# A change to a kernel

A Trainium2 kernel in Tile. Each change is traced through the code before it is run; then its result is given, and at the end why.

## The inputs

From the reference program:

~~~python
D_MODEL = 1024
BATCH = 1
SEQ = 1024
DEPTH = 1
DEC_BATCH = 1
DEC_SEQ = 1024
PAST_LEN = 128
HEAD_DIM = 64
A_HEADS = 8
A_KV = 2
B_HEADS = 8
B_KV = 2
A_WIDTH = A_HEADS * HEAD_DIM
B_WIDTH = B_HEADS * HEAD_DIM
WINDOW = 128
BLOCK = 128
N_META = 16
GRID_W = 64
ROPE_THETA = 10000.0
LN_EPS = 1e-5
RMS_EPS = 1e-6
NEG_INF = -1e30
ALPHA = (2.0 * DEPTH) ** 0.25
BETA = (8.0 * DEPTH) ** -0.25
IN_SPLITS = (A_HEADS * HEAD_DIM, A_KV * HEAD_DIM, A_KV * HEAD_DIM, A_WIDTH,
             B_HEADS * HEAD_DIM, B_KV * HEAD_DIM, B_KV * HEAD_DIM, B_WIDTH,
             D_MODEL, D_MODEL)
D_IN = sum(IN_SPLITS)
kernel_name = "hybrid_window_axial_gqa_encoder"
_drawn_inputs = setup_inputs
def setup_inputs(seed: int = 0) -> dict:
    key = jax.random.key(seed)
    ks = jax.random.split(key, 13)
    f32 = jnp.float32
    return {
        "x_prompt": jax.random.normal(ks[0], (BATCH, SEQ, D_MODEL), f32),
        "x_sample": jax.random.normal(ks[1], (DEC_BATCH, DEC_SEQ, D_MODEL), f32),
        "meta_tokens": jax.random.normal(ks[2], (N_META, D_MODEL), f32),
        "w_in": jax.random.normal(ks[3], (DEPTH, D_MODEL, D_IN), f32) * D_MODEL ** -0.5,
        "attn_a_sink": jax.random.normal(ks[4], (DEPTH, A_HEADS), f32) * 0.5,
        "q_norm_b": 1.0 + 0.02 * jax.random.normal(ks[5], (DEPTH, HEAD_DIM), f32),
        "k_norm_b": 1.0 + 0.02 * jax.random.normal(ks[6], (DEPTH, HEAD_DIM), f32),
        "w_branch_a": jax.random.normal(ks[7], (DEPTH, A_WIDTH, D_MODEL), f32) * (A_WIDTH ** -0.5 * BETA),
        "w_branch_b": jax.random.normal(ks[8], (DEPTH, B_WIDTH, D_MODEL), f32) * (B_WIDTH ** -0.5 * BETA),
        "w_out": jax.random.normal(ks[9], (DEPTH, D_MODEL, D_MODEL), f32) * (D_MODEL ** -0.5 * BETA),
        "ln_gain": 1.0 + 0.02 * jax.random.normal(ks[10], (DEPTH, D_MODEL), f32),
        "ln_bias": 0.02 * jax.random.normal(ks[11], (DEPTH, D_MODEL), f32),
    }
def setup_inputs(seed=0):
    import zlib
    import numpy as np
    out = dict(_drawn_inputs(seed))
    spreads = {}
    factors = {'meta_tokens': 8.0,
     'w_in': 4.794,
     'attn_a_sink': 8.0,
     'q_norm_b': 8.0,
     'k_norm_b': 8.0,
     'w_branch_a': 5.43,
     'w_branch_b': 8.0,
     'w_out': 4.8,
     'ln_gain': 2.919,
     'ln_bias': 2.83}
    for name, (base, spread) in spreads.items():
        noise = np.random.default_rng([zlib.crc32(name.encode()), seed]).standard_normal(out[name].shape)
        drawn = base * np.exp(spread * noise) if base else spread * noise
        out[name] = __import__('jax').numpy.asarray(drawn.astype(out[name].dtype))
    for name, factor in factors.items():
        out[name] = (out[name] * factor).astype(out[name].dtype)
    return out
~~~

## The kernel

This version passes the check below. Parts that the changes do not touch are left out, as marked.

~~~python
from contextlib import ExitStack
import heapq
import math
import re
from types import SimpleNamespace
import numpy as np
import concourse.bass as bass
from concourse import mybir
from concourse._compat import with_exitstack
F32 = mybir.dt.float32
F32R = mybir.dt.float32r
BF16 = mybir.dt.bfloat16
# ... lines 13 to 15 left out
AX = mybir.AxisListType
PSUM = bass.MemoryType.PSUM
DRAM = bass.MemoryType.DRAM
P = 128
D = 1024
S = 1024
NT = S // P
KT = D // P
HD = 64
NH = 8
# ... lines 26 to 36 stand in the diff
    "act": {"pe": 0.28, "act": 0.13, "dve": 0.15, "pool": 0.18, "dma": 0.18},
    "dve": {"pe": 0.26, "act": 0.13, "dve": 0.13, "pool": 0.16, "dma": 0.15},
    "pool": {"pe": 0.15, "act": 0.08, "dve": 0.09, "pool": 0.1, "dma": 0.15},
}
# ... lines 41 to 55 stand in the diff
COL = {"qa": 0, "ka": 512, "za": 768, "qb": 1280, "kb": 1792, "zb": 2048, "ga": 2560, "gb": 3584}
def constants():
    def table(pos, dim):
        inv = (np.float32(10000.0) ** (-np.arange(0, dim, 2, dtype=np.float32) / np.float32(dim))).astype(np.float32)
        ang = pos.astype(np.float32)[:, None] * inv[None]
        return np.cos(ang), np.sin(ang)
    def ta(pos):
        c, s = table(pos, 64)
        return np.stack([np.concatenate([c, c], 1), np.concatenate([-s, s], 1)], 1)
    def tb(row, col):
        cr, sr = table(row, 32)
        cc, sc = table(col, 32)
        return np.stack([np.concatenate([cr, cr, cc, cc], 1), np.concatenate([-sr, sr, -sc, sc], 1)], 1)
    tok = np.arange(S)
    meta = np.arange(NM)
    tiles = lambda t: np.ascontiguousarray(t.reshape(NT, P, 2, HD).transpose(1, 0, 2, 3)).astype(np.float32)
    c = {}
    c["rope_a"] = tiles(ta(tok + NM))
    c["rope_b"] = tiles(tb(tok // 64, tok % 64))
    c["rope_ma"] = ta(meta).astype(np.float32)
    c["rope_mb"] = tb(meta - NM, meta - NM).astype(np.float32)
# ... lines 77 to 89 stand in the diff
    def __init__(self, buf, shape, dims, box, steps=()):
        self.buf, self.shape, self.dims, self.box, self.steps = buf, tuple(shape), dims, box, steps
    def _with(self, shape, dims, box, *step):
        return View(self.buf, shape, dims, box, self.steps + (step,))
    def __getitem__(self, idx):
        full = idx if isinstance(idx, tuple) else (idx,)
        full += (slice(None),) * (len(self.shape) - len(full))
        shape, dims, box = [], [], list(self.box)
        for i, n, r in zip(full, self.shape, self.dims):
            one = not isinstance(i, slice)
            l, h, _ = (i, i + 1, 1) if one else i.indices(n)
            if r is not None:
                box[r] = (box[r][0] + l, box[r][0] + h)
            if not one:
                shape.append(h - l)
                dims.append(r)
        return self._with(shape, dims, box, "__getitem__", (idx,), {})
    def rearrange(self, pattern, **sizes):
        left, right = (re.findall(r"\([^)]*\)|\S+", side) for side in pattern.split("->"))
        size, dim = dict(sizes), {}
        for group, n, r in zip(left, self.shape, self.dims):
            names = group.strip("()").split()
            known = [size[k] for k in names if k in size]
            for k in names:
                size.setdefault(k, n // math.prod(known))
                dim[k] = r if len(names) == 1 else None
        groups = [g.strip("()").split() for g in right]
        return self._with([math.prod(size[k] for k in g) for g in groups],
                          [dim[g[0]] if len(g) == 1 else None for g in groups], self.box, "rearrange", (pattern,), sizes)
    def bitcast(self, dtype):
        return self._with(self.shape, self.dims, self.box, "bitcast", (dtype,), {})
    def unsqueeze(self, i):
        put = lambda t, v: (*t[:i], v, *t[i:])
        return self._with(put(self.shape, 1), put(self.dims, None), self.box, "unsqueeze", (i,), {})
    def to_broadcast(self, shape):
        return self._with(shape, [None] * len(shape), self.box, "to_broadcast", (shape,), {})
# ... lines 126 to 132 left out
        self.make, self.space, self.real, self.uses, self.before, self.ring = make, space, None, [], (), None
# ... lines 134 to 140 left out
        self.plan, self.real, self.id = plan, real, name
    def __getattr__(self, name):
        return lambda *a, **k: self.plan.record(self, name, a, k)
class Plan:
# ... lines 145 to 150 left out
    def tile(self, pool, shape, dtype, tag=None, name=None, bufs=1, space="sbuf"):
        name = name or tag
        buf = Buf(lambda: pool.tile(shape, dtype, name=name, **({"tag": tag, "bufs": bufs} if tag else {})), space)
        if tag is None:
            buf.real = buf.make()
        else:
            ring = buf.ring = self.rings.setdefault((id(pool), tag), [])
            buf.tag = tag
            ring.append(buf)
            for o in ring[-1 - bufs:-bufs]:
                o.over = True
            buf.before = [u[0] for o in ring[-1 - bufs:-bufs] + ring[-2 - bufs:-1 - bufs] for u in o.uses]
        return View(buf, shape, range(len(shape)), [(0, n) for n in shape])
    def record(self, eng, name, a, k):
# ... lines 165 to 170 left out
        for v in views:
            assert not v.buf.over, "the slot of a tile is given away before its last use"
            w = any(v is o for o in outs)
            bank = v.buf.space == "psum"
# ... lines 175 to 203 left out
    def issue(self):
# ... lines 205 to 217 left out
        for _ in self.ops:
            t, e = min((self.free[e] if ready[e] else max(self.free[e], wait[e][0][0]), e)
                       for e in self.free if ready[e] or wait[e])
            while wait[e] and wait[e][0][0] <= t:
# ... lines 222 to 247 left out
def encoder(ctx, tc, d, out):
# ... lines 249 to 251 left out
    dma = nc.sync.dma_start
    act = nc.scalar.activation
    tt = nc.vector.tensor_tensor
    ptt = nc.gpsimd.tensor_tensor
    mm = nc.tensor.matmul
    def pool(name, bufs, stack=ctx, space="sbuf", **k):
# ... lines 258 to 263 left out
    dram = pool("scratch", 1, space="dram")
    wp = pool("w", 1)
    xp = pool("x", 2)
# ... lines 267 to 271 left out
    ysc = [[dram.tile([P, 4, P], F32, name=f"ysc{b}_{i}") for i in range(2 * NT)] for b in range(2)]
# ... lines 273 to 276 left out
    def bank(tag, bufs, n=512):
        return ps_b.tile([P, n], F32, tag=tag, bufs=bufs)
    def rsqrt_steps(pool, x, n, rows, tag):
        y = pool.tile([P, n], F32, tag=tag + "y", name=tag + "y")[:rows]
        a = pool.tile([P, n], F32, tag=tag + "a", name=tag + "a")[:rows]
        ts, stt = nc.vector.tensor_scalar, nc.vector.scalar_tensor_tensor
# ... lines 283 to 303 left out
    def weight(pool, src, kt, tag, sub=None):
        cols = src.shape[1]
        hi = pool.tile([P, kt, cols], F32R, tag=tag + "h")
        lo = pool.tile([P, kt, cols], F32R, tag=tag + "l")
# ... lines 308 to 313 left out
        return (hi, lo), [lambda k=k, o=o: piece(k, o) for o in range(0, cols, n) for k in range(kt)]
# ... lines 315 to 319 left out
    def x_tile():
        return [xp.tile([P, KT, P], F32R, tag="x" + e) for e in "hl"]
    def load_x(src, x=None, k0=0, sub=None):
        hi, lo = x = x or x_tile()
        for k in range(0, src.shape[1], 4):
            f = xp.tile([P, 4, P], F32, tag="xf", bufs=XF)
# ... lines 326 to 345 left out
    def rope(pool, b, src, tab, nh, rows, tags):
        t1, t2, o = (pool.tile([P, nh, HD], F32, tag=tag, name="rope_" + tag, bufs=n)[:rows] for tag, n in tags)
        C, Sn = tab
        tt(out=t1, in0=src, in1=C.unsqueeze(1).to_broadcast([rows, nh, HD]), op=ALU.mult)
        nb, w = (1, 32) if b == 0 else (2, 16)
        s4 = src.rearrange("p h (b s w) -> p h b s w", b=nb, s=2)
        o4 = t2.rearrange("p h (b s w) -> p h b s w", b=nb, s=2)
# ... lines 353 to 358 left out
        def finish(rstd=None):
            if rstd is None:
                ptt(out=o, in0=t1, in1=t2, op=ALU.add)
            else:
                tt(out=o, in0=t1, in1=rstd.unsqueeze(2).to_broadcast([rows, nh, HD]), op=ALU.mult)
            return o
        return finish
    def rms_steps(pool, src, nh, rows, tag):
        sq = pool.tile([P, nh, HD], F32, tag=tag + "s", name=tag + "sq", bufs=1)[:rows]
        act(sq, src, AF.Square)
        ms = pool.tile([P, nh], F32, tag=tag + "ms", name=tag + "ms")[:rows]
        rstd, steps = rsqrt_steps(pool, ms, nh, rows, tag)
        steps = [lambda: nc.vector.reduce_sum(out=ms, in_=sq, axis=AX.X),
                 lambda: nc.vector.tensor_scalar(out=ms, in0=ms, scalar1=1.0 / HD, scalar2=1e-6, op0=ALU.mult, op1=ALU.add)] + steps
# ... lines 373 to 375 left out
    def gates(x, i, c, w, bank_, pool_, tag=("sg", 2), later=None):
        pg = bank(*bank_)
        project(pg, x, w, KT, 0, 512)
        sg = pool_.tile([P, 512], F32, tag=tag[0], name="sg", bufs=tag[1])
        def store(src=sg):
            act(sg, src, AF.Sigmoid)
            dma(gsc[i][c], sg)
        if later is None:
            store(pg)
        else:
            act(sg, pg, AF.Copy)
            later.append(store)
    GATE = [COL[n] + h for h in (0, 512) for n in ("ga", "gb")]
    ac_ctx, first = ExitStack(), ExitStack()
    ac = pool("ac", 1, ac_ctx)
    ws = pool("ws", 1, first)
    wk = pool("wk1", 2, first)
    stage = lambda: wk.tile([P, 512], F32, tag="wf", bufs=WF1)
# ... lines 394 to 400 left out
    ident = load(const, "ident", [P, P], d["ident"])
    def rope_tile(b):
        return ac.tile([P, NT, 2, HD], F32, tag=f"rope{b}", bufs=1)
    def fold(o, src, g):
        rows, nt = src.shape[0], src.shape[1]
        ptt(out=o[:, :, 0], in0=src[:, :, 0], in1=g[:rows].unsqueeze(1).to_broadcast([rows, nt, HD]), op=ALU.mult)
        g4 = g[:rows].rearrange("p (b s w) -> p b s w", b=2, s=2)
        for t in range(nt):
            s4 = src[:, t, 1].rearrange("p (b s w) -> p b s w", b=2, s=2)
            o4 = o[:, t, 1].rearrange("p (b s w) -> p b s w", b=2, s=2)
            for s in range(2):
                ptt(out=o4[:, :, s], in0=s4[:, :, s], in1=g4[:, :, 1 - s], op=ALU.mult)
        return o
    gains = ac.tile([P, 2, HD], F32, name="gains")
    for i, n in enumerate(("qg", "kg")):
        dma(gains[:, i], d[n].to_broadcast([P, HD]))
    rope_a = rope_tile(0)
    dma(rope_a, d["rope_a"])
# ... lines 419 to 429 stand in the diff
        rstd, steps = rms_steps(wk, kps[1], NKV, rows, "rq")
        rotated = [rope(wk, b, kps[b], tabs[b], NKV, rows, (ROPE_TAGS, (("ra1", 1), ("ra2", 1), ("rao", 2)))[b]) for b in range(2)]
        act(vs[:, :, :, 0:64], vps, AF.Copy)
        tt(out=vs[:, :, :, 64:128], in0=vps, in1=vs[:, :, :, 0:64].bitcast(F32), op=ALU.subtract)
# ... lines 434 to 440 stand in the diff
        act(s1[up, :, 0], tr[up], AF.Copy)
        act(s1[up, :, 1], tr[dn], AF.Copy)
        act(s1[dn, :, 1], tr[dn], AF.Copy)
        tt(out=s1[dn, :, 0], in0=tr[up], in1=s1[up, :, 0].bitcast(F32), op=ALU.subtract)
        tt(out=s1[dn, :, 1], in0=tr[dn], in1=s1[dn, :, 1].bitcast(F32), op=ALU.subtract)
    def meta():
        xm = xp.tile([P, KT, NM], F32, tag="xf", name="xm", bufs=XF)
        dma(xm, d["metat"])
        rope_m = [load(ac, "rope_ma", [NM, 1, 2, HD], d["rope_ma"].unsqueeze(1)),
                  load(ac, "rope_mb", [NM, 1, 2, HD], d["rope_mb"].unsqueeze(1))]
        fold(rope_m[1], rope_m[1], gains[:, 1])
        xm_ = [wk.tile([P, KT, NM], F32R, tag="xm" + e, bufs=1) for e in "hl"]
        nc.vector.tensor_copy(xm_[0], xm)
        tt(out=xm_[1], in0=xm, in1=xm_[0].bitcast(F32), op=ALU.subtract)
        psm = misc()[:NM]
        project(psm, xm_, wkv, KT, 0, 512)
# ... lines 457 to 497 stand in the diff
    for i in range(2 * NT):
        g, t = i // NT, i % NT
        nx = x
        ps = misc()
        keep_x(x, i)
        project(ps, x, wkv, KT, 0, 512)
        if i + 1 < 2 * NT:
            nx = load_x(d["xt"][i + 1]) if i else x1
# ... lines 506 to 517 stand in the diff
        if i >= 2 * NT - 2:
            late.append(x)
        else:
            gates(x, i, 0, wg[0], ("pj", 1), wk)
        if i == 2:
            meta()
            attention_constants()
        if i == 4:
            w[0, 0] = load_weight(wp, w_in(COL["qa"]), KT, "w0")
        x = nx
    gates(late[0], 2 * NT - 2, 0, wg[0], ("pj", 1), wk)
    early = kept_x(0)
    gates(late[1], 2 * NT - 1, 0, wg[0], ("o", 1), wk)
    plan.issue()
    first.close()
# ... lines 533 to 562 stand in the diff
        ps = []
        def fetch():
            blk["x"] = early if (b, g, t) == (0, 0, 0) else kept_x(g * NT + t)
        def fill(which, i):
            if i == 0:
                ps.append(bank("o" if which and (b, g, t) == (0, 0, 0) else "pj", 1))
            xh, xl = blk["x"]
            wh, wl = w[b, which]
            mm(ps[-1], lhsT=xh[:, i], rhs=wh[:, i], start=i == 0, stop=False)
            mm(ps[-1], lhsT=xh[:, i], rhs=wl[:, i], start=False, stop=False)
            mm(ps[-1], lhsT=xl[:, i], rhs=wh[:, i], start=False, stop=i == KT - 1)
        def rotate():
            q3 = ps[0].rearrange("p (h e) -> p h e", h=NH)
            if b:
                blk["rstd"], blk["steps"] = rms_steps(wk, q3, NH, P, "rq")
            blk["rot"] = rope(wk, b, q3, (rqs[b][:, t, 0], rqs[b][:, t, 1]), NH, P, ROPE_TAGS)
        def rotated():
            blk["q"] = blk["rot"](blk.get("rstd")).rearrange("p h e -> p (h e)")
        def silu():
            z = blk["z"] = wk.tile([P, 512], F32, tag="z", name="z")
            act(z, ps[1], AF.Tanh, scale=0.5)
            nc.vector.scalar_tensor_tensor(out=z, in0=z, scalar=1.0, in1=ps[1], op0=ALU.add, op1=ALU.mult)
        at(t0 - 0.7 * ln, fetch, ("fetch", b))
        for k in range(KT):
            at(t0 + 0.5 + k * (ln * 0.7 - 0.5) / KT, lambda k=k: fill(0, k), ("fillq", b))
            at(t0 + ln + 0.2 + k * ln * 0.8 / KT, lambda k=k: fill(1, k), ("fillz", b))
        at(t0 + ln * 0.7 + 0.1, rotate, "rotate")
        if b:
            for i in range(13):
                at(t0 + ln * 0.7 + 1.0 + 0.35 * i, lambda i=i: blk["steps"][i](), ("rotated", b))
            at(t0 + ln * 0.7 + 6.0, rotated, ("rotated", b))
# ... lines 594 to 770 stand in the diff
    rqs = [rope_a, rope_bq]
    def weight_b(i, t0):
        c = COL[("qb", "zb")[i]]
        pieces = []
        def piece(k):
            if k == 0:
                w[1, i], pieces[:] = weight(wp, w_in(c), KT, f"w{i}", (None, ptt)[WSUB[i]])
# ... lines 778 to 789 stand in the diff
                if (b, g) == (0, 1) and t == NT - 2:
# ... lines 791 to 801 stand in the diff
        fn()
    plan.key = 1e6
    raw = []
    wg = [load_weight(wp, w_in(GATE[2 + i]), KT, f"w{i}", (None, ptt)[WSUB[2 + i]]) for i in range(2)]
    x = kept_x(0)
    for i in range(2 * NT):
        nx = kept_x(i + 1) if i + 1 < 2 * NT else None
        for c in range(2):
            if i <= GSPLIT:
                gates(x, i, 2 + c, wg[c], ("pj", 1), wk, (ROPE_TAGS + (("rqs", 1),))[2 * i + c], raw)
            else:
                gates(x, i, 2 + c, wg[c], ("st", 2), wk)
        x = nx
        if i == GSPLIT:
            plan.key = 2e6
            for store in raw:
                store()
            plan.issue()
            att.close()
            ac_ctx.close()
            wd = pool("wd", 1, reuse_waits="tile")
            wk = pool("wk3", 2, reuse_waits="tile")
            wb = [weight(wd, d[n], 4, n) for n in ("wba", "wbb")]
            lnp = [wk.tile([P, D], F32, name=n, bufs=1) for n in ("ln_gain", "ln_bias")]
            pieces = [p for _, ps in wb for p in ps]
            wb = [u for u, _ in wb]
        if i > GSPLIT:
            for p in pieces[:2]:
                p()
            pieces = pieces[2:]
    for p in pieces:
        p()
    wo = [load_weight(wp, d["w_out"][:, c * 512:(c + 1) * 512], KT, f"w{c}") for c in range(2)]
    for t, n in zip(lnp, ("ln_gain", "ln_bias")):
        dma(t, d[n].to_broadcast([P, D]))
    def load_y(i):
        y = x_tile()
        for b in range(2):
            load_x(ysc[b][i], y, 4 * b)
        sg = wk.tile([P, 4, 512], F32, tag="sg")
        for c in range(4):
            dma(sg[:, c], gsc[i][c])
        return y, sg
    nxt = load_y(0)
    for i in range(2 * NT):
# ... lines 847 to 854 stand in the diff
        for c in range(4):
            tt(out=sg[:, c], in0=us[c], in1=sg[:, c], op=ALU.mult)
        if i + 1 < 2 * NT:
            nxt = load_y(i + 1)
        dma(xr, d["xtok"][i * P:(i + 1) * P])
# ... lines 860 to 866 stand in the diff
            tr = tr.rearrange("p (c q) -> p c q", c=4)
            act(mh[:, r], tr, AF.Copy)
            tt(out=ml[:, r], in0=tr, in1=mh[:, r].bitcast(F32), op=ALU.subtract)
        stats = wk.tile([P, 2, 6], F32, tag="stats")
        for c in range(2):
            pw = misc()
            project(pw, (mh, ml), wo[c], KT, 0, 512)
            xc = xr[:, c * 512:(c + 1) * 512]
            nc.vector.scalar_tensor_tensor(out=xc, in0=xc, scalar=ALPHA, in1=pw, op0=ALU.mult, op1=ALU.add)
# ... lines 876 to 878 left out
        nc.vector.tensor_scalar(out=mv[:, 1:2], in0=mv[:, 1:2], scalar1=1e-5, scalar2=None, op0=ALU.add)
        stt = nc.vector.scalar_tensor_tensor
        stt(out=xr, in0=xr, scalar=mv[:, 0:1], in1=lnp[0], op0=ALU.subtract, op1=ALU.mult)
        rstd = rsqrt(wk, mv[:, 1:2], 1, P, "ln")
        for c in range(2):
            cs = slice(c * 512, (c + 1) * 512)
            stt(out=xr[:, cs], in0=xr[:, cs], scalar=rstd, in1=lnp[1][:, cs], op0=ALU.mult, op1=ALU.add)
            dma(out[i // NT][0, (i % NT) * P:(i % NT + 1) * P, cs], xr[:, cs])
    plan.issue()
_OUTS = [((1, 1024, 1024), "float32"), ((1, 1024, 1024), "float32")]
def kernel(**inputs):
# ... lines 890 to 893 left out
    a = {n: np.asarray(v) for n, v in inputs.items()}
    xs = np.concatenate([a["x_prompt"][0], a["x_sample"][0]], 0)
    arrs = {
        "xt": xs.reshape(2 * NT, P, KT, P).transpose(0, 3, 2, 1),
        "xtok": xs,
        "metat": a["meta_tokens"].reshape(NM, KT, P).transpose(2, 1, 0),
        "w_in": a["w_in"][0],
        "wkv": np.concatenate([a["w_in"][0][:, c:c + 256] for c in (COL["ka"], COL["kb"])], 1),
        "sink": a["attn_a_sink"],
# ... lines 903 to 913 left out
    for name, v in arrs.items():
        v = np.ascontiguousarray(v)
        arrays[f"in_{name}_dram"] = v
        args[name] = nc.dram_tensor(f"in_{name}_dram", v.shape, _mybir.dt.from_np(v.dtype), kind="ExternalInput").ap()
    outs = []
    for i, (shape, dtype) in enumerate(_OUTS):
        dt = _mybir.dt.from_np(np.dtype(dtype))
        outs.append(nc.dram_tensor(f"out_{i}_dram", shape, dt, kind="ExternalOutput").ap())
# ... lines 922 to 925 left out
~~~

## The check

Each version is built for the chip and then run in the instruction-level simulator with its race detector on. The run must end, and the outputs must be finite and agree with the reference within bounds. A version can fail by a data race, a semaphore race, a deadlock, NaN or inf, wrong values, a read of memory that it has not written, or a refusal by the build. The simulator fills memory that was never written with NaN and refuses most reads of bytes that still belong to an earlier tile. Tile gives a tile its slot at its first write; tiles of one tag take their slots in the order in which the code first writes them, while other ready work may be reordered; a deadlock over slots is found when the kernel is built.

## Change 1, to the kernel above

~~~diff
--- before.py
+++ after.py
@@ -26,11 +26,8 @@
 NKV = 2
 G = 4
 NM = 16
-CK = 512
-NC = S // CK
-CT = CK // P
 XF = 3
-WF, WF1 = 3, 8
+WF1 = 8
 GSPLIT = 1
 DELAY = {
     "pe": {"pe": 0.0, "act": 0.2, "dve": 0.2, "pool": 0.22, "dma": 0.2},
@@ -41,15 +38,17 @@
 TABLES = {AF.Exp: "exp", AF.Tanh: "exp", AF.Sigmoid: "sigmoid"}
 TABLE_LOAD = 1.28
 DMA_ISSUE, DMA_START, DMA_DONE = 0.475, 1.1, 0.9
-PB = (4, 3, 3)
+PB = (7, 3, 3)
+KB = 5
+BC, BR = 348, 116
+NB = 3
 OFF = (3, 3)
 ROPE_TAGS = (("rq1", 1), ("rq2", 1), ("rqo", 2))
-EARLY = (3.7, 10.0)
-LEAD = 4.55
 WSUB = (0, 1, 1, 1)
-BOOST = {"rotate": 12, "silu": 12, ("fillq", 0): 2.3, ("fillz", 0): 0.4, ("max", 0): 1.8, ("maxima", 0): 1.8, ("shift", 1): -1.2,
-         ("scores", 0): 1.3, ("split_p", 1): -0.6, ("values", 0): -4.9, ("scale_z", 0): 4.1}
-POOL_SPLITS = ()
+BOOST = {"rotate": 12, "silu": 12}
+LN = (11.2, 18.0)
+AT = ({"queries": 15.0, "scores": 8.0, "head": 1.0, "exps": 2.0, "part": 2.5},
+      {"queries": 21.0, "scores": 6.0, "head": 4.0, "exps": 1.5, "part": 2.5})
 ALPHA = 2.0 ** 0.25
 SCALE = HD ** -0.5
 NEG = -1e30
@@ -77,13 +76,9 @@
     m = np.zeros((P, 400), np.float32)
     q = np.arange(P)[:, None]
     k = np.arange(P)[None, :]
-    m[:, 0:128] = np.where(k >= q, 0.0, NEG)
-    m[:, 256:384] = np.where(k <= q, 0.0, NEG)
+    m[:, 0:128] = np.where(k >= q, 0.0, -NEG)
+    m[:, 272:400] = np.where(k <= q, 0.0, -NEG)
     c["mask"] = m
-    c["delta"] = -np.eye(NH, dtype=np.float32)
-    o = np.zeros((10, NKV, CK), np.float32)
-    o[:8] = 1.0
-    c["ones"] = o
     c["ident"] = np.eye(P, dtype=np.float32)
     return c
 class View:
@@ -419,11 +414,10 @@
     rope_bk = rope_tile(1)
     dma(rope_bk, d["rope_b"])
     fold(rope_bk, rope_bk, gains[:, 1])
-    scratch = lambda name, shape: [[[dram.tile(shape, F32, name=f"{name}{b}{g}{c}") for c in range(NC)] for g in range(2)]
-                                   for b in range(2)]
-    kd1 = [[[dram.tile([P, NKV, S], F32, name=f"kd1a{g}")] for g in range(2)], scratch("kd1", [P, NKV, CK])[1]]
-    kd2 = scratch("kd2", [74, NKV, CK])
-    vd = scratch("vd", [P, CT, NKV, P])
+    scratch = lambda name, shape: [[dram.tile(shape, F32, name=f"{name}{b}{g}") for g in range(2)] for b in range(2)]
+    kd = scratch("kd", [P, NKV, S])
+    vd = scratch("vd", [S, NKV, P])
+    vmd = dram.tile([NM, 2, NKV, P], F32, name="vmd")
     def keys_values(ps, rows, tabs, s1, vs):
         kps = [ps[:, b * 256:b * 256 + 128].rearrange("p (v e) -> p v e", v=NKV) for b in range(2)]
         vps = ps.rearrange("p (b c) -> p b c", b=2)[:, :, 128:256].rearrange("p b (v e) -> p b v e", v=NKV)
@@ -434,7 +428,7 @@
         for step in steps:
             step()
         kd = [rotated[0](), rotated[1](rstd)]
-        tr = bank("tr", 2)[:, 0:2 * P].rearrange("p (b t) -> p b t", b=2)[:, :, :rows]
+        tr = bank("sx", 3)[:, 0:2 * P].rearrange("p (b t) -> p b t", b=2)[:, :, :rows]
         for b in range(2):
             nc.tensor.transpose(tr[:, b], kd[b].rearrange("p v e -> p (v e)"), ident[:rows, :rows])
         up, dn = slice(0, 64), slice(64, 128)
@@ -457,41 +451,17 @@
         s1 = wk.tile([P, 2, NKV, P], F32R, tag="s1")[:, :, :, :NM]
         sv = wk.tile([P, 2, NKV, P], F32R, tag="sv")[:NM]
         keys_values(psm, NM, [(r[:, 0, 0], r[:, 0, 1]) for r in rope_m], s1, sv)
-        for b in range(2):
-            (k1, k2), v = mk[b], vm[b]
-            for t in (k1, k2, v):
-                nc.vector.memset(t.bitcast(F32), 0.0)
-            nc.vector.memset(k2[64:72, :, 0:NM + 1].bitcast(F32), 1.0)
-            nc.vector.memset(k2[64:74, :, NM:NM + 1].bitcast(F32), 1.0)
-            nc.vector.tensor_copy(k1[:, :, 0:NM], s1[:, b].bitcast(F32))
-            nc.vector.tensor_copy(k2[0:64, :, 0:NM], s1[0:64, b].bitcast(F32))
-            for r in (0, 32):
-                nc.vector.tensor_copy(v[r:r + NM], sv[:, b].bitcast(F32))
-            for g in range(2):
-                for c in range(NC):
-                    dma(kd2[b][g][c][64:74], d["ones"])
-    mk = [(ac.tile([P, NKV, 32], F32R, name=f"mk1{b}"), ac.tile([74, NKV, 32], F32R, name=f"mk2{b}")) for b in range(2)]
-    vm = [ac.tile([64, NKV, P], F32R, name=f"vm{b}") for b in range(2)]
+        nc.vector.tensor_copy(mk, s1[:, :, :, 0:NM].bitcast(F32))
+        dma(vmd, sv.bitcast(F32))
+    mk = ac.tile([P, 2, NKV, NM], F32R, name="mk")
     mask = ac.tile([P, 400], BF16, name="mask")
-    xrow = ac.tile([P, NH], F32, name="xrow")
-    sink8 = ac.tile([P, NH], F32, name="sink8")
-    skh = ac.tile([1, NH], F32R, name="skh")
-    skl = ac.tile([1, NH], F32, name="skl")
-    mbuf = [ac.tile([P, 74], F32, name=f"mbuf{i}") for i in range(3)]
+    nsink = ac.tile([P, NH], F32, name="nsink")
     def attention_constants():
         m = wk.tile([P, 512], F32, tag="sg", name="maskf")[:, 0:400]
         dma(m, d["mask"])
         nc.vector.tensor_copy(mask, m)
-        dma(xrow[64:72], d["delta"])
-        dma(sink8, d["sink"].to_broadcast([P, NH]))
-        nc.vector.tensor_scalar_mul(sink8, sink8, 1.0 / SCALE)
-        nc.vector.tensor_copy(skh, sink8[0:1])
-        tt(out=skl, in0=sink8[0:1], in1=skh.bitcast(F32), op=ALU.subtract)
-        dma(xrow[72:73], skh.bitcast(F32))
-        dma(xrow[73:74], skl)
-        for t in mbuf:
-            nc.vector.memset(t, 0.0)
-            nc.vector.memset(t[:, 72:74], 1.0)
+        dma(nsink, d["sink"].to_broadcast([P, NH]))
+        nc.vector.tensor_scalar_mul(nsink, nsink, -1.0)
     wg = []
     w, late = {}, []
     wg[:] = [load_weight(p_, w_in(c), KT, tag) for p_, tag, c in ((ws, "w3", GATE[0]), (wp, "w1", GATE[1]))]
@@ -506,12 +476,10 @@
         s1 = wk.tile([P, 2, NKV, P], F32R, tag="s1")
         sv = wk.tile([P, 2, NKV, P], F32R, tag="sv")
         keys_values(ps, P, [(r[:, t, 0], r[:, t, 1]) for r in (rope_a, rope_bk)], s1, sv)
-        ch, j = t // CT, t % CT
-        cs = slice(j * P, (j + 1) * P)
+        ts = slice(t * P, (t + 1) * P)
         for b in range(2):
-            dma(kd1[b][g][ch if b else 0][:, :, cs if b else slice(t * P, (t + 1) * P)], s1[:, b].bitcast(F32))
-            dma(kd2[b][g][ch][0:64, :, cs], s1[0:64, b].bitcast(F32))
-            dma(vd[b][g][ch][:, j], sv[:, b].bitcast(F32))
+            dma(kd[b][g][:, :, ts], s1[:, b].bitcast(F32))
+            dma(vd[b][g][ts], sv[:, b].bitcast(F32))
         gates(x, i, 1, wg[1], ("o", 1), wk)
         if i == 2 * NT - 1:
             w[0, 1] = load_weight(wp, w_in(COL["za"]), KT, "w1")
@@ -533,30 +501,44 @@
     att = ExitStack()
     kvp = pool("kv", 3, att, reuse_waits="tile")
     wk = pool("wk", 2, att, reuse_waits="tile")
-    stage = lambda: xp.tile([P, 512], F32, tag="wf", bufs=WF)
+    stage = lambda: xp.tile([P, 4, P], F32, tag="xf", name="wf", bufs=XF).rearrange("p a b -> p (a b)")
     line = []
     def at(time, fn, boost=None):
         line.append((time, len(line), fn, BOOST.get(boost, 0.0)))
     chunks = {}
     def window(t):
         return max(t - 1, 0), min(t + 2, NT)
+    def keys(b, c):
+        if b:
+            n = min(S - c * BC, BC)
+            return [(False, c * BC, n)] + [(True, 0, NM)] * (c == NB - 1)
+        lo, hi = window(c)
+        return [(False, lo * P, (c + 1 - lo) * P), (True, 0, NM)] + [(False, (c + 1) * P, P)] * (hi > c + 1)
+    def rows(b, c):
+        return sum(n for *_, n in keys(b, c)) // (4 if b == 0 else 3) if b == 0 or c < NB - 1 else BR
     def chunk(b, g, e, c):
         if (b, g, e, c) not in chunks:
-            if e == 2:
-                t = kvp.tile([P, CT, NKV, P], F32R, tag="v", name="v")
-                dma(t.bitcast(F32), vd[b][g][c])
-            elif e == 1:
-                t = kvp.tile([P, NKV, CK], F32R, tag="k2", name="k2")
-                dma(t[0:74].bitcast(F32), kd2[b][g][c])
+            at_ = 0
+            if e:
+                t = kvp.tile([P, 4, NKV, P], F32R, tag="v", name="v", bufs=4)
+                r = rows(b, c)
+                for meta_, i, m in keys(b, c):
+                    while m:
+                        j, o = divmod(at_, r)
+                        k, w = (m // r * r, m // r) if o == 0 and m >= r else (min(m, r - o), 1)
+                        src = vmd[0:NM, b] if meta_ else vd[b][g]
+                        dst = t[o:o + k // w, j:j + w].bitcast(F32)
+                        dma(dst, src[i:i + k].rearrange("(w p) v e -> p w v e", w=w))
+                        at_, i, m = at_ + k, i + k, m - k
             else:
-                t = kvp.tile([P, NKV, CK], F32R, tag="k1", name="k1", bufs=4)
-                if b:
-                    dma(t.bitcast(F32), kd1[1][g][c])
-                else:
-                    lo, hi = window(c)
-                    n = (hi - lo) * P
-                    dma(t[:, :, 0:n].bitcast(F32), kd1[0][g][0][:, :, lo * P:hi * P])
-                    nc.gpsimd.tensor_copy(t[:, :, n:n + NM], mk[0][0][:, :, 0:NM].bitcast(F32))
+                t = kvp.tile([P, NKV, 400], F32R, tag="k", name="k", bufs=KB)
+                for meta_, i, m in keys(b, c):
+                    o = t[:, :, at_:at_ + m]
+                    if meta_:
+                        nc.gpsimd.tensor_copy(o, mk[:, b].bitcast(F32))
+                    else:
+                        dma(o.bitcast(F32), kd[b][g][:, :, i:i + m])
+                    at_ += m
             chunks[b, g, e, c] = t
         return chunks[b, g, e, c]
     def block_proj(b, g, t, blk, t0, ln):
@@ -594,177 +576,130 @@
         else:
             at(t0 + ln * 0.7 + 0.5, rotated, ("rotated", b))
         at(t0 + ln + ln * 0.8 + 0.2, silu, "silu")
+    up, dn = slice(0, 64), slice(64, 128)
+    def queries(kvh, blk, s):
+        tr = bank("tr", 1).rearrange("p (c q) -> p c q", c=4)[:, 0:2]
+        for c in range(2):
+            nc.tensor.transpose(tr[:, c], blk["q"][:, (2 * kvh + c) * P:(2 * kvh + c + 1) * P], ident)
+        q1 = s["q1"] = wk.tile([P, 512], F32R, tag="q1", name="q1", bufs=3)
+        q2 = s["q2"] = wk.tile([P, 512], F32R, tag="q2", name="q2", bufs=3)
+        nc.gpsimd.memset(q2[dn].bitcast(F32), 0.0)
+        q1p = q1.rearrange("p (c s q) -> p c s q", c=2, s=2)
+        q2p = q2.rearrange("p (c s q) -> p c s q", c=2, s=2)
+        act(q1p[up, :, 0], tr[up], AF.Copy, scale=-SCALE)
+        act(q1p[dn, :, 1], tr[dn], AF.Copy, scale=-SCALE)
+        act(q1p[dn, :, 0], tr[up], AF.Copy, scale=-SCALE)
+        act(q1p[up, :, 1], tr[dn], AF.Copy, scale=-SCALE)
+        for i, r in enumerate((up, dn)):
+            nc.vector.scalar_tensor_tensor(out=q2p[up, :, i], in0=tr[r], scalar=-SCALE, in1=q1p[r, :, i].bitcast(F32),
+                                           op0=ALU.mult, op1=ALU.subtract)
+    def gather(s):
+        o4 = s["o"].rearrange("p (a s q) -> p a s q", a=2, s=2)
+        oc = wk.tile([P, 2, P], F32, tag="oc", name="oc", bufs=1)
+        yu = s["yu"] = wk.tile([P, 2, P], F32, tag="yu", name="yu", bufs=1)
+        act(oc[up], o4[dn, :, 0], AF.Copy)
+        act(oc[dn], o4[up, :, 1], AF.Copy)
+        tt(out=yu[up], in0=o4[up, :, 0], in1=oc[up], op=ALU.add)
+        tt(out=yu[dn], in0=o4[dn, :, 1], in1=oc[dn], op=ALU.add)
+    def scale_z(kvh, blk, s):
+        rs = s["rs"][:, :, 0]
+        nc.vector.reciprocal(rs, rs)
+        zr = s["zr"] = wk.tile([P, G, HD], F32, tag="zr", name="zr", bufs=1)
+        ptt(out=zr, in0=blk["z"].rearrange("p (h e) -> p h e", h=NH)[:, kvh * G:(kvh + 1) * G],
+            in1=rs.unsqueeze(2).to_broadcast([P, G, HD]), op=ALU.mult)
+    def gate(b, g, t, kvh, s):
+        tr = bank("tr", 1)
+        for c in range(2):
+            nc.tensor.transpose(tr[:, c * P:(c + 1) * P], s["zr"][:, 2 * c:2 * c + 2].rearrange("p h e -> p (h e)"), ident)
+        y = wk.tile([P, 2, P], F32, tag="y", name="y")
+        nc.vector.scalar_tensor_tensor(out=y, in0=tr[:, 0:256].rearrange("p (c q) -> p c q", c=2), scalar=0.5,
+                                       in1=s["yu"], op0=ALU.mult, op1=ALU.mult)
+        dma(ysc[b][g * NT + t][:, 2 * kvh:2 * kvh + 2], y)
     def unit(b, g, t, kvh, blk, t0, ln):
-        key_chunk = lambda e, c: chunk(b, g, e, c)
-        nr = 74 if b == 0 else 72
-        nm = NM + 1 if b == 0 else NM
-        tiles = list(range(NT)) if b else [j for j in (t - 1, t, t + 1) if 0 <= j < NT]
-        ns = len(tiles) + 1
-        par = (2 * (NT * (2 * b + g) + t) + kvh) % 3
-        s = {}
-        up, dn = slice(0, 64), slice(64, 128)
-        def queries():
-            s["mx"] = wk.tile([P, 2, G], F32, tag="mx", name="mx")
-            tr = bank("tr", 2).rearrange("p (c q) -> p c q", c=4)[:, 0:2]
-            for c in range(2):
-                nc.tensor.transpose(tr[:, c], blk["q"][:, (2 * kvh + c) * P:(2 * kvh + c + 1) * P], ident)
-            q1 = s["q1"] = wk.tile([P, 512], F32R, tag="q1", name="q1", bufs=3)
-            q2 = s["q2"] = wk.tile([P, 512], F32R, tag="q2", name="q2", bufs=3)
-            q1p = q1.rearrange("p (c s q) -> p c s q", c=2, s=2)
-            q2p = q2.rearrange("p (c s q) -> p c s q", c=2, s=2)
-            act(q1p[up, :, 0], tr[up], AF.Copy)
-            act(q1p[dn, :, 1], tr[dn], AF.Copy)
-            act(q1p[dn, :, 0], tr[up], AF.Copy)
-            act(q1p[up, :, 1], tr[dn], AF.Copy)
-            tt(out=q2p[up, :, 0], in0=tr[up], in1=q1p[up, :, 0].bitcast(F32), op=ALU.subtract)
-            tt(out=q2p[up, :, 1], in0=tr[dn], in1=q1p[dn, :, 1].bitcast(F32), op=ALU.subtract)
-        def maxima_a(h2):
-            mx = s["mx"]
-            lo, hi = window(t)
-            n = (hi - lo) * P
-            ww = n + NM
-            m0 = 0 if t > 0 else P
-            sx = bank("sx", 1, 1024).rearrange("p (h k) -> p h k", h=2)
-            for h in range(2):
-                mm(sx[:, h, 0:ww], lhsT=s["q1"][:, (h2 + h) * P:(h2 + h + 1) * P], rhs=key_chunk(0, t)[:, kvh, 0:ww],
-                   start=True, stop=True)
-            for h in range(2):
-                junk = wk.tile([P, 400], BF16, tag="junk", name="junk", bufs=1)
-                wm = n if t == NT - 1 else ww
-                nc.vector.tensor_tensor_reduce(
-                    out=junk[:, 0:wm], in0=sx[:, h, 0:wm], in1=mask[:, m0:m0 + wm], op0=ALU.add, op1=ALU.max,
-                    scale=1.0, scalar=-3e38, accum_out=mx[:, 0, h2 + h:h2 + h + 1])
-            if t == NT - 1:
-                nc.vector.reduce_max(out=mx[:, 1, h2:h2 + 2], in_=sx[:, :, n:ww], axis=AX.X)
-                if h2:
-                    tt(out=mx[:, 0], in0=mx[:, 0], in1=mx[:, 1], op=ALU.max)
-        def maxima_b(h):
-            mx, q_h = s["mx"], s["q1"][:, h * P:(h + 1) * P]
-            sx = bank("sx", 1, 1024)
-            for c in range(NC):
-                mm(sx[:, c * 512:(c + 1) * 512], lhsT=q_h, rhs=key_chunk(0, c)[:, kvh], start=True, stop=True)
-            nc.vector.reduce_max(out=mx[:, 0, h:h + 1], in_=sx, axis=AX.X)
-        def maxima_meta():
-            mx = s["mx"]
-            trm = bank("tr", 2)[:, 0:G * NM].rearrange("p (h m) -> p h m", h=G)
-            for i in range(G):
-                mm(trm[:, i], lhsT=s["q1"][:, i * P:(i + 1) * P], rhs=mk[b][0][:, kvh, 0:NM], start=True, stop=True)
-            nc.vector.reduce_max(out=mx[:, 1], in_=trm, axis=AX.X)
-        def maxima():
-            mx = s["mx"]
-            tt(out=mbuf[par][:, 64 + kvh * G:64 + (kvh + 1) * G], in0=mx[:, 0],
-               in1=mx[:, 1] if b else sink8[:, kvh * G:(kvh + 1) * G], op=ALU.max)
-        def shift():
-            q2 = s["q2"]
-            tr = bank("tr", 2)[0:74, 0:P]
-            nc.tensor.transpose(tr, mbuf[par], ident)
+        cs = list(range(NB)) if b else [t]
+        n = [sum(m for *_, m in keys(b, c)) for c in cs]
+        r = rows(b, t if b == 0 else 0)
+        np_ = [-(-m // r) for m in n]
+        parts = [(i, j) for i, m in enumerate(np_) for j in range(m)]
+        m0 = 0 if t > 0 else P
+        heads = slice(kvh * G, (kvh + 1) * G)
+        s = {"p": {}, "part": {}}
+        def scores(h):
+            if h == 0:
+                s["mn"] = wk.tile([P, G, NB], F32, tag="mn", name="mn", bufs=4)
+                s["nb"] = wk.tile([P, G], F32, tag="nb", name="nb", bufs=4)
+                s["rs"] = wk.tile([P, G, NB], F32, tag="rs", name="rs", bufs=4)
+            s["sx", h] = []
+            for i, c in enumerate(cs):
+                sx = bank("sx", 3)[:, 0:n[i]]
+                s["sx", h].append(sx)
+                k = chunk(b, g, 0, c)[:, kvh, 0:n[i]]
+                for q in "q1", "q2":
+                    mm(sx, lhsT=s[q][:, h * P:(h + 1) * P], rhs=k, start=q == "q1", stop=q == "q2")
+            for i, sx in enumerate(s["sx", h]):
+                mn = s["mn"][:, h, i:i + 1]
+                if b:
+                    nc.vector.tensor_reduce(out=mn, in_=sx, op=ALU.min, axis=AX.X)
+                else:
+                    p = s["p"][h, 0] = wk.tile([P, 400], F32, tag=f"p{h if h < 3 else kvh}", name="p", bufs=PB[0])
+                    nc.vector.tensor_tensor_reduce(
+                        out=p[:, 0:n[i]], in0=sx, in1=mask[:, m0:m0 + n[i]], op0=ALU.add, op1=ALU.min,
+                        scale=1.0, scalar=3e38, accum_out=mn)
+        def shift(h):
+            mn, nb, stt = s["mn"], s["nb"], nc.vector.scalar_tensor_tensor
+            if b:
+                stt(out=nb[:, h:h + 1], in0=mn[:, h, 0:1], scalar=mn[:, h, 1:2], in1=mn[:, h, 2:3], op0=ALU.min, op1=ALU.min)
+            elif h == 1 or h == 3:
+                hs = slice(h - 1, h + 1)
+                tt(out=nb[:, hs], in0=mn[:, hs, 0], in1=nsink[:, kvh * G + h - 1:kvh * G + h + 1], op=ALU.min)
+        def exps(h):
+            for i, sx in enumerate(s["sx", h]):
+                if b:
+                    s["p"][h, i] = wk.tile([P, 400], F32, tag=f"p{i}", name="p", bufs=PB[0])
+                p = s["p"][h, i][:, 0:n[i]]
+                act(p, sx if b else p, AF.Exp, scale=-1.0, bias=s["nb"][:, h:h + 1], accum_out=s["rs"][:, h, i:i + 1])
+        def sinks():
+            se = wk.tile([P, G], F32, tag="se", name="se")
+            ptt(out=se, in0=s["nb"], in1=nsink[:, heads], op=ALU.subtract)
+            act(se, se, AF.Exp)
+            ptt(out=s["rs"][:, :, 0], in0=s["rs"][:, :, 0], in1=se, op=ALU.add)
+        def sums():
+            for i in (1, 2):
+                ptt(out=s["rs"][:, :, 0], in0=s["rs"][:, :, 0], in1=s["rs"][:, :, i], op=ALU.add)
+        def part(k):
+            i, j = parts[k]
+            m = min(r, n[i] - j * r)
+            st = bank("st", 2)[0:m]
             for h in range(G):
-                act(q2[64:nr, h * P:(h + 1) * P], tr[64:nr], AF.Copy, scale=xrow[64:nr, kvh * G + h:kvh * G + h + 1])
-        def scores(i):
-            j = NT if i == 0 else tiles[i - 1]
-            m = 32 if i == 0 else P
-            if i == 0:
-                k1, k2 = (k[0:r, kvh] for k, r in zip(mk[b], (P, nr)))
-            else:
-                part = lambda c, o: c[:, kvh, o * P:(o + 1) * P]
-                k1 = part(key_chunk(0, j // CT), j % CT) if b else part(key_chunk(0, t), j - window(t)[0])
-                k2 = part(key_chunk(1, j // CT), j % CT)[0:nr]
-            pst = bank("st", 2)[0:m]
-            mm(pst, lhsT=k1, rhs=s["q1"], start=True, stop=False)
-            mm(pst, lhsT=k2, rhs=s["q2"][0:nr], start=False, stop=True)
-            p = wk.tile([P, 512], F32, tag="p", name="p", bufs=PB[0])[0:m]
-            ph = wk.tile([P, 512], F32R, tag="ph", name="ph", bufs=PB[1])
-            s[i] = [p, ph]
-            act(p, pst, AF.Exp, scale=SCALE)
-            if b == 0 and i and j != t:
-                sg = 1 if j < t else -1
-                p3 = p.rearrange("p (h q) -> p h q", h=G)
-                nc.gpsimd.affine_select(out=p3, in_=p3, pattern=[[0, G], [-sg, P]], base=0,
-                                        channel_multiplier=sg, compare_op=ALU.is_ge, fill=0.0)
-            else:
-                act(ph[0:m], pst, AF.Exp, scale=SCALE)
-        def split_p(i):
-            p, ph = s[i]
-            j = NT if i == 0 else tiles[i - 1]
-            if i == 0:
-                tt(out=ph[32:64], in0=p, in1=ph[0:32].bitcast(F32), op=ALU.subtract)
-                return
-            if b == 0 and j != t:
-                nc.vector.tensor_copy(ph, p)
-            pl = wk.tile([P, 512], F32R, tag="pl", name="pl", bufs=PB[2])
-            (ptt if b and i in POOL_SPLITS else tt)(out=pl, in0=p, in1=ph.bitcast(F32), op=ALU.subtract)
-            s[i].append(pl)
-        def sums(i):
-            p = s[i][0]
-            if i == 0:
-                return
-            if i == 2:
-                s["acc"] = wk.tile([P, 512], F32, tag="acc", name="acc")
-                ptt(out=s["acc"], in0=s[1][0], in1=p, op=ALU.add)
-                ptt(out=s["acc"][0:nm], in0=s["acc"][0:nm], in1=s[0][0][0:nm], op=ALU.add)
-            elif i > 2:
-                ptt(out=s["acc"], in0=s["acc"], in1=p, op=ALU.add)
-        def values(i):
-            if i == 0:
+                nc.tensor.transpose(st[:, h * P:(h + 1) * P], s["p"][h, i][:, j * r:j * r + m], ident)
+            ph = wk.tile([P, 512], F32R, tag="ph", name="ph", bufs=PB[1])[0:m]
+            pl = wk.tile([P, 512], F32R, tag="pl", name="pl", bufs=PB[2])[0:m]
+            s["part"][k] = ph, pl
+            act(ph, st, AF.Copy)
+            tt(out=pl, in0=st, in1=ph.bitcast(F32), op=ALU.subtract)
+        def values(k):
+            if k == 0:
                 s["o"] = bank("o", 1)
-                mm(s["o"], lhsT=vm[b][:, kvh], rhs=s[0][1][0:64], start=True, stop=False)
-                return
-            _, ph, pl = s[i]
-            vt = key_chunk(2, tiles[i - 1] // CT)[:, tiles[i - 1] % CT, kvh]
-            mm(s["o"], lhsT=vt, rhs=ph, start=False, stop=False)
-            mm(s["o"], lhsT=vt, rhs=pl, start=False, stop=i == ns - 1)
-        def gather():
-            o4 = s["o"].rearrange("p (a s q) -> p a s q", a=2, s=2)
-            oc = wk.tile([P, 2, P], F32, tag="oc", name="oc", bufs=1)
-            yu = s["yu"] = wk.tile([P, 2, P], F32, tag="yu", name="yu", bufs=1)
-            act(oc[up], o4[dn, :, 0], AF.Copy)
-            act(oc[dn], o4[up, :, 1], AF.Copy)
-            tt(out=yu[up], in0=o4[up, :, 0], in1=oc[up], op=ALU.add)
-            tt(out=yu[dn], in0=o4[dn, :, 1], in1=oc[dn], op=ALU.add)
-        def row_sums():
-            rs = s["rs"] = wk.tile([P, G], F32, tag="rs", name="rs")
-            tr = bank("tr", 2)
-            for h in range(G):
-                nc.tensor.transpose(tr[:, h * P:(h + 1) * P], s["acc"][:, h * P:(h + 1) * P], ident)
-            nc.vector.reduce_sum(out=rs, in_=tr.rearrange("p (h q) -> p h q", h=G), axis=AX.X)
-        def scale_z():
-            rs = s["rs"]
-            nc.vector.reciprocal(rs, rs)
-            zr = s["zr"] = wk.tile([P, G, HD], F32, tag="zr", name="zr", bufs=1)
-            ptt(out=zr, in0=blk["z"].rearrange("p (h e) -> p h e", h=NH)[:, kvh * G:(kvh + 1) * G],
-                in1=rs.unsqueeze(2).to_broadcast([P, G, HD]), op=ALU.mult)
-        def gate():
-            tr = bank("tr", 2)
-            for c in range(2):
-                nc.tensor.transpose(tr[:, c * P:(c + 1) * P], s["zr"][:, 2 * c:2 * c + 2].rearrange("p h e -> p (h e)"), ident)
-            y = wk.tile([P, 2, P], F32, tag="y", name="y")
-            nc.vector.scalar_tensor_tensor(out=y, in0=tr[:, 0:256].rearrange("p (c q) -> p c q", c=2), scalar=0.5,
-                                           in1=s["yu"], op0=ALU.mult, op1=ALU.mult)
-            dma(ysc[b][g * NT + t][:, 2 * kvh:2 * kvh + 2], y)
-        slot = ln / ns
-        lead = LEAD
-        e = t0 - EARLY[b]
-        if b:
-            at(e - 13.4, queries, ("queries", b))
-            for h in range(G):
-                at(e - 11.2 + 1.4 * h, lambda h=h: maxima_b(h), ("max", b))
-            at(e - 9, maxima_meta, ("maxima_meta", b))
-        else:
-            at(e - 12.5, queries, ("queries", b))
-            at(e - 10.3, lambda: maxima_a(0), ("max", b))
-            at(e - 8.3, lambda: maxima_a(2), ("max", b))
-        at(e - 6.3, maxima, ("maxima", b))
-        at(e - 5.5, shift, ("shift", b))
-        for i in range(ns):
-            ti = t0 + i * slot
-            at(ti - lead, lambda i=i: scores(i), ("scores", b))
-            at(ti - lead + 1.0, lambda i=i: split_p(i), ("split_p", b))
-            at(ti - lead + 1.05, lambda i=i: sums(i), ("sums", b))
-            at(ti, lambda i=i: values(i), ("values", b))
-        at(t0 + ln - slot + 0.45, gather, ("gather", b))
-        at(t0 + ln + 1.4, row_sums, ("row_sums", b))
-        at(t0 + ln + 2.4, scale_z, ("scale_z", b))
-        at(t0 + ln + 5.0, gate, ("gate", b))
+            i, j = parts[k]
+            m = min(r, n[i] - j * r)
+            v = chunk(b, g, 1, cs[i])[0:m, j, kvh]
+            for e, p in enumerate(s["part"][k]):
+                mm(s["o"], lhsT=v, rhs=p, start=k + e == 0, stop=k + e == len(parts))
+        T = AT[b]
+        at(t0 - T["queries"], lambda: queries(kvh, blk, s), ("queries", b))
+        for h in range(G):
+            th = t0 - T["scores"] - T["head"] * (G - 1 - h)
+            at(th, lambda h=h: scores(h), ("scores", b))
+            at(th + 1.0, lambda h=h: shift(h), ("shift", b))
+            at(th + T["exps"], lambda h=h: exps(h), ("exps", b))
+        at(t0 - T["scores"] + 4.0, sums if b else sinks, ("sums", b))
+        slot = ln / len(parts)
+        for k in range(len(parts)):
+            at(t0 + k * slot - T["part"], lambda k=k: part(k), ("part", b))
+            at(t0 + k * slot, lambda k=k: values(k), ("values", b))
+        at(t0 + ln - slot + 0.45, lambda: gather(s), ("gather", b))
+        at(t0 + ln + 2.4, lambda: scale_z(kvh, blk, s), ("scale_z", b))
+        at(t0 + ln + 5.0, lambda: gate(b, g, t, kvh, s), ("gate", b))
     rope_bq = rope_tile(1)
     dma(rope_bq, d["rope_b"])
     fold(rope_bq, rope_bq, gains[:, 0])
@@ -778,12 +713,12 @@
             pieces[k]()
         for k in range(KT):
             at(t0 + 0.9 * k, lambda k=k: piece(k))
-    clock, last = 0.0, 10.3
+    clock, last = 0.0, LN[0]
     for b in range(2):
         for g in range(2):
             for t in range(NT):
                 blk = {}
-                ln = 16.0 if b or (g == 1 and t == NT - 1) else 10.3
+                ln = LN[b or g == 1 and t == NT - 1]
                 block_proj(b, g, t, blk, clock - min(3, 2.6 + 0.2 * t if b > g else 3) * last, last)
                 for kvh in range(NKV):
                     unit(b, g, t, kvh, blk, clock + kvh * ln, ln)
@@ -791,11 +726,10 @@
                     weight_b(0, clock - 3.0)
                     weight_b(1, clock + 2 * ln - 11)
                 nb, ng = (b, g + 1) if g == 0 else (b + 1, 0)
-                if nb < 2:
-                    for e in range(3):
-                        for c in range(NC):
-                            if t == NT - 1 and (c == 0 or e == 0 and nb):
-                                at(clock + 0.1 * e + 0.2 * c, lambda e=e, c=c, nb=nb, ng=ng: chunk(nb, ng, e, c))
+                if nb < 2 and t == NT - 1:
+                    for e in range(2):
+                        for c in range(NB if nb else 2):
+                            at(clock + ln * ((0, 0.1, 1), (0, 1.4, 1.75))[e][c], lambda e=e, c=c, nb=nb, ng=ng: chunk(nb, ng, e, c))
                 clock, last = clock + 2 * ln, ln
     for time, _, fn, boost in sorted(line, key=lambda e: e[:2]):
         plan.key = time - boost
@@ -847,8 +781,7 @@
         y, sg = nxt
         mh, ml = (wk.tile([P, KT, P], F32R, tag="m" + e, bufs=1) for e in "hl")
         xr = wk.tile([P, D], F32, tag="xr")
-        sx = bank("sx", 1, 1024)
-        us = [bank("pj", 1), bank("o", 1), sx[:, 0:512], sx[:, 512:1024]]
+        us = [bank("pj", 1), bank("o", 1), bank("sx", 3), bank("sx", 3)]
         for c in range(4):
             half, b = c // 2, c % 2
             project(us[c], [t[:, 4 * b:4 * b + 4] for t in y], wb[b], 4, half * 512, 512)
@@ -860,7 +793,7 @@
         for half in range(2):
             m = sg[:, 2 * half]
             ptt(out=m, in0=m, in1=sg[:, 2 * half + 1], op=ALU.add)
-            tr = bank("tr", 2)
+            tr = bank("tr", 1) if half else bank("sx", 3)
             for c in range(4):
                 nc.tensor.transpose(tr[:, c * P:(c + 1) * P], m[:, c * P:(c + 1) * P], ident)
             r = slice(4 * half, 4 * half + 4)
~~~

### Trace

1. The diff, in order.
 - Constants: `PB=(7,3,3)`, `KB`, `BC,BR=348,116`, `NB=3`, `LN`, and `AT` replaces `EARLY` and `LEAD`.
 - Mask: the sign flips and the third part moves to columns 272:400; `delta` and `ones` go.
 - DRAM: `kd`, `vd [S,NKV,P]` and `vmd` replace the chunked scratch.
 - `keys_values`: transposes into tag `sx` (3).
 - `meta` and constants: `mk` and `nsink` replace `mk/vm/xrow/sink8/mbuf`.
 - `chunk`: tags `k` (5) and `v` (4).
 - `unit`: negated scores with queries on the partitions, `mn/nb/rs` (4), `p0..p2` (7), transposes in `part`.
 - Block loop: new lengths and prefetch times. Final phase: `sx` and `tr` as single banks.

2. PSUM banks. The printed tags were pj 1, o 1, tr 2, sx 2 (one tile of 1024 columns) and st 2, which is 8. They are now pj 1, o 1, tr 1, sx 3 and st 2, also 8. The tag that `misc` uses is in left-out lines. The printed sum closes.

3. Does the mask line up with the keys? At t=0 the keys are 128, 16 meta and 128 = 272, read from `m0=128`: zeros up to column 272, then the triangle at 272:400. At t=3 they are 256+16+128 = 400 from 0, and at t=7 256+16 = 272 from 0. Masked entries add +1e30 to negated scores, so `Exp` with `scale=-1.0` gives zero. The mapping is right.

4. Does `v` match `part`? At t=3, r=100. Keys 0:200 go in one DMA with w=2, 56 rows go to `j=2`, meta to rows 56:72, 28 rows to 72:100, and 100 rows to `j=3`. At t=0, r=68: 68, then 60, meta 8+8, then 60 and 68, filling four parts of 68. For b=1 the chunks have 348, 348 and 328+16=344 keys; r=116, and the last part has 112 rows (96+16). `vmd` is written in `meta` by `dma(vmd, sv.bitcast(F32))`, before the second phase. Every row that is read has a writer.

5. Is the hi/lo product intact? `s1` holds hi on partitions 0–63 and lo on 64–127. `q1` holds the hi query on both halves; `q2` holds lo on the upper half and `nc.gpsimd.memset(q2[dn]...)` zeros the rest. The sum is qh·kh+qh·kl+ql·kh. GpSimd touches only SBUF here, as the Trainium skill's PSUM page demands. In `queries`, `scalar_tensor_tensor` takes one PSUM and one SBUF tensor, which that page allows.

6. The accumulation flags in `values`: `start` is true at k=0, e=0 only; `stop` at k=len−1, e=1, since k+e is then `len(parts)`. Group order is sound.

7. Does the ring of seven `p` tiles give a slot away too early for b=1? Each tag takes four tiles per unit. For p2, the eighth allocation is the next unit's `exps(3)` at t0+18−6+1.5 = t0+13.5. The old unit's part 8 runs at t0+16−2.5 = t0+13.5. The times tie, and `sorted(line, key=lambda e: e[:2])` breaks a tie by append number; the older unit was appended first, so its part goes first. That closes the assertion, and shows that ties are decided by append order.

8. The same rule is to be applied inside one b=0 unit. Who writes `nb` before `exps` reads it? The only b=0 writer is in `shift`:
 `elif h == 1 or h == 3:` … `tt(out=nb[:, hs], ...)` with `hs = slice(h - 1, h + 1)`.
 So column 0 is written by `shift(1)`, and column 2 by `shift(3)`. The reader is `exps(h)`: `bias=s["nb"][:, h:h + 1]`.
 Times with `AT[0]`, scores 8, head 1, exps 2:
 - h=0: th=t0−11; scores −11, shift −10 (does nothing), exps −9.
 - h=1: th=t0−10; scores −10, shift −9, exps −8.
 - h=2: th=t0−9; scores −9, shift −8 (nothing), exps −7.
 - h=3: th=t0−8; scores −8, shift −7, exps −6.
 `exps(0)` and `shift(1)` tie at t0−9, `exps(2)` and `shift(3)` at t0−7.

9. Could rounding separate the tie? For the first unit, clock=0 and kvh=0, so t0=0: (0−8−3)+2 = −9 and (0−8−2)+1 = −9, exact in floating point. The loop appends scores, shift, exps for h=0 before anything for h=1, so `exps(0)` has the lower number and runs first.

10. Could `boost` or the plan's own ordering mend this? `BOOST` has only `rotate` and `silu`, and it changes `plan.key`, not the order in which `fn()` is called. Part of `record` is left out, but dependencies come from recorded order: when `exps(0)` is recorded, no write to `nb` exists, so the read has nothing to wait for, and the later `shift(1)` can only be ordered behind that read. `nb` itself is created in `scores(0)` by `wk.tile([P, G], F32, tag="nb", ...)` with no memset, so no earlier line writes these bytes under this name.

11. What does the first unit read? `nb` column 0 of a tile with no write at all; Tile gives a slot at the first write, so the bias operand belongs to a tile that has not yet been written. Its bytes are fresh or still another tile's. At `exps(2)` column 2 is likewise unwritten, although `shift(1)` has by then written columns 0 and 1. Every b=0 unit has this order, apart from possible rounding.

12. Does b=1 share it? There `shift(h)` writes column h itself at th+1.0, and `exps(h)` follows at th+1.5. All three `mn` columns are written in `scores(h)`. `sums` at t0−2 follows `exps(3)` at t0−4.5. That branch is sound.

13. Two of the remaining single-slot tiles, for b=0: `yu` is made at t0+11.2−2.8+0.45 = t0+8.85 and read by `gate` at t0+16.2; the next is made at t0+20.05. `zr` is made at t0+13.6 and read at t0+16.2, with the next at t0+24.8. No clash.

14. Weighing: layout, banks, flags and rings hold where printed. The fault in steps 8–11 does not depend on engine timing, since it is fixed by the recording order, and it occurs in the first attention unit. The forecast is a read of `nb` before it is written. NaN in the output would only be its consequence, and a refusal by the builder is the less likely face of the same fault.

Verdict before the run: it reads memory that it has not written, or goes out of bounds (chance of passing: 5 in 100).

### Result

The version read memory that it had not written, or went out of bounds.

~~~text
RuntimeError: Attempt to read data for sbuf tensor nb_2967 (id: 396) accessed memory that's potentially conflicting with
  - wf_678 (line 148, id: 98)
~~~

## Trying a fix

Steps 8 to 11 found this fault. The `nb_2967` of the message is the `nb` tile whose column `exps(0)` takes as `bias` before `shift(1)` has written it; `wf_678` is the earlier tile named beside those bytes.

~~~diff
--- before.py
+++ after.py
@@ -48,5 +48,5 @@
 BOOST = {"rotate": 12, "silu": 12}
 LN = (11.2, 18.0)
-AT = ({"queries": 15.0, "scores": 8.0, "head": 1.0, "exps": 2.0, "part": 2.5},
+AT = ({"queries": 15.0, "scores": 8.0, "head": 1.0, "exps": 2.5, "part": 2.5},
       {"queries": 21.0, "scores": 6.0, "head": 4.0, "exps": 1.5, "part": 2.5})
 ALPHA = 2.0 ** 0.25
~~~

`shift(1)` stays at t0-9 and `exps(0)` moves to t0-8.5; `shift(3)` stays at t0-7 and `exps(2)` moves to t0-6.5. Half a unit outweighs any rounding. `exps(3)`, at t0-5.5, still precedes `sinks` at t0-4 and `part(0)` at t0-2.5. No tile is created in the b=0 `exps`, so its rings and space stay as they are. What remains is a fault that the early stop hid, in the new `v` layout, the b=1 rings or the numbers. Chance of passing: 82 in 100.

The patched version passed the check.

The run confirms that moving `exps` past the `shift` that writes its column removes the refused read, and no second fault showed; the patched version was not run on a chip. The patch cures the order at its source. It moves the odd heads too, which were already in order: `exps(1)` goes from t0-8 to t0-7.5. That gives up half a unit of planned lead before `sinks` and `part(0)`, and no part of the change.

## Why change 1 failed

The deciding rule is in the code: `sorted(line, key=lambda e: e[:2])` orders by time and then by append number, and the calls are made, and their work recorded, in that order. The check's stated refusal of a read of bytes that still belong to an earlier tile turned the order into a failure. Before the change the distance was wide: for b=0 `shift` stood at t0 − 9.2 and the first `scores` with its `Exp` at t0 − 4.55. A chip would be harmed too: the Trainium skill's ScalarE page has the bias enter the result before the function, so stale bytes would change the exponentials (not run).

The trace in hindsight. The forecast was right, and by the real cause. Steps 8 and 9 decided it: the tie at t0 − 9 and the append order. The result settles the doubt in step 11, "fresh or still another tile's": another tile's. It also settles the alternative left in step 14: the builder did not refuse the kernel. Step 10 leaned partly on `record`, whose body is left out in part, for how dependencies are taken; step 2 left the tag of `misc` open. The patched version passed with nothing but the b=0 time of `exps` moved, which bears the tie out as the whole fault that the check saw.

To carry over. When calls are placed by computed times, work out the times of the writer and of each reader of what it writes, and settle ties by the sort's second key. A call that writes columns for two heads, as `shift` does here, has to come before the readers of both.
